# A change to a kernel

A Trainium2 kernel in Tile. Each change is traced through the code before it is run; then its result is given, and at the end why.

## The reference

~~~python
import jax, jax.numpy as jnp
from jax import lax
import numpy as np
D_MODEL = 1024
BATCH = 1
SEQ = 1024
DEPTH = 1
CHUNK = 64
N_META = 16
D_MIX = D_MODEL
D_ATTN = D_MIX // 2
HEAD_DIM = 64
N_HEADS = D_ATTN // HEAD_DIM
D_POOL = D_MIX - D_ATTN
POOL_WINDOWS = (2, 4, 8, 16)
N_POOL_GROUPS = len(POOL_WINDOWS)
POOL_GROUP_DIM = D_POOL // N_POOL_GROUPS
D_IN = 3 * D_ATTN + N_HEADS + D_POOL
D_FF = ((8 * D_MODEL + 3 * 256 - 1) // (3 * 256)) * 256
Q_BLOCK = 128
EPS = 1e-6
kernel_name = "hymba_fox_poolformer_block"
def _rmsnorm(x, w):
    x32 = x.astype(jnp.float32)
    y = x32 * lax.rsqrt(jnp.mean(x32 * x32, axis=-1, keepdims=True) + EPS)
    return (y * w.astype(jnp.float32)).astype(x.dtype)
def _forgetting_attention(q, k, v, cum_logf):
    L = q.shape[2]
    scale = HEAD_DIM ** -0.5
    outs = []
    for q0 in range(0, L, Q_BLOCK):
        q1 = min(q0 + Q_BLOCK, L)
        qb = q[:, :, q0:q1]
        kp = k[:, :, :q1]
        vp = v[:, :, :q1]
        s = jnp.einsum("bhqd,bhkd->bhqk", qb, kp).astype(jnp.float32) * scale
        s = s + (cum_logf[:, :, q0:q1, None] - cum_logf[:, :, None, :q1])
        t_idx = jnp.arange(q0, q1)[:, None]
        s_idx = jnp.arange(q1)[None, :]
        s = jnp.where(s_idx <= t_idx, s, -jnp.inf)
        p = jax.nn.softmax(s, axis=-1).astype(v.dtype)
        outs.append(jnp.einsum("bhqk,bhkd->bhqd", p, vp))
    return jnp.concatenate(outs, axis=2)
def _trailing_mean_minus_self(u, window):
    L = u.shape[1]
    cs = jnp.concatenate([jnp.zeros_like(u[:, :1]), jnp.cumsum(u, axis=1)], axis=1)
    t = jnp.arange(L)
    lo = jnp.maximum(t + 1 - window, 0)
    total = cs[:, 1:] - cs[:, lo]
    count = (t + 1 - lo).astype(jnp.float32)[None, :, None]
    return total / count - u
def _layer(h, norm1_w, w_in, b_fgate, q_norm_w, k_norm_w, w_pool, pool_scale,
           w_out, norm2_w, w_gate, w_up, w_down):
    B, L, _ = h.shape
    n1 = _rmsnorm(h, norm1_w)
    proj = n1 @ w_in.astype(h.dtype)
    q, k, v, fg, u = jnp.split(
        proj, [D_ATTN, 2 * D_ATTN, 3 * D_ATTN, 3 * D_ATTN + N_HEADS], axis=-1)
    q = _rmsnorm(q.reshape(B, L, N_HEADS, HEAD_DIM), q_norm_w).transpose(0, 2, 1, 3)
    k = _rmsnorm(k.reshape(B, L, N_HEADS, HEAD_DIM), k_norm_w).transpose(0, 2, 1, 3)
    v = v.reshape(B, L, N_HEADS, HEAD_DIM).transpose(0, 2, 1, 3)
    log_f = jax.nn.log_sigmoid((fg + b_fgate.astype(fg.dtype)).astype(jnp.float32))
    cum_logf = jnp.cumsum(log_f.transpose(0, 2, 1), axis=-1)
    a_out = _forgetting_attention(q, k, v, cum_logf)
    a_out = a_out.transpose(0, 2, 1, 3).reshape(B, L, D_ATTN)
    u32 = u.astype(jnp.float32)
    pooled = jnp.stack(
        [_trailing_mean_minus_self(u32[..., g * POOL_GROUP_DIM:(g + 1) * POOL_GROUP_DIM], w)
         for g, w in enumerate(POOL_WINDOWS)], axis=2).astype(h.dtype)
    p_out = jnp.einsum("blgc,gcd->blgd", pooled, w_pool.astype(h.dtype)).reshape(B, L, D_POOL)
    p_out = p_out * pool_scale.astype(h.dtype)
    mix = jnp.concatenate([a_out, p_out], axis=-1) @ w_out.astype(h.dtype)
    h = h + mix
    n2 = _rmsnorm(h, norm2_w)
    ffn = (jax.nn.silu(n2 @ w_gate.astype(h.dtype)) * (n2 @ w_up.astype(h.dtype))) @ w_down.astype(h.dtype)
    return h + ffn
def setup_inputs(seed: int = 0) -> dict:
    key = jax.random.key(seed)
    ks = jax.random.split(key, 16)
    x = jax.random.normal(ks[0], (BATCH, SEQ, D_MODEL), jnp.float32)
    meta_tokens = jax.random.normal(ks[1], (N_META, D_MODEL), jnp.float32)
    norm1_w = 1.0 + 0.05 * jax.random.normal(ks[2], (DEPTH, D_MODEL), jnp.float32)
    w_in = jax.random.normal(ks[3], (DEPTH, D_MODEL, D_IN), jnp.float32) * D_MODEL ** -0.5
    w_in = w_in.at[:, :, 3 * D_ATTN:3 * D_ATTN + N_HEADS].multiply(0.1)
    b_fgate = 2.0 + 2.0 * jax.random.uniform(ks[4], (DEPTH, N_HEADS), jnp.float32)
    q_norm_w = 1.0 + 0.05 * jax.random.normal(ks[5], (DEPTH, HEAD_DIM), jnp.float32)
    k_norm_w = 1.0 + 0.05 * jax.random.normal(ks[6], (DEPTH, HEAD_DIM), jnp.float32)
    w_pool = jax.random.normal(ks[7], (DEPTH, N_POOL_GROUPS, POOL_GROUP_DIM, POOL_GROUP_DIM),
                               jnp.float32) * POOL_GROUP_DIM ** -0.5
    pool_scale = 1.0 + 0.1 * jax.random.normal(ks[8], (DEPTH, D_POOL), jnp.float32)
    w_out = jax.random.normal(ks[9], (DEPTH, D_MIX, D_MODEL), jnp.float32) * D_MIX ** -0.5
    norm2_w = 1.0 + 0.05 * jax.random.normal(ks[10], (DEPTH, D_MODEL), jnp.float32)
    w_gate = jax.random.normal(ks[11], (DEPTH, D_MODEL, D_FF), jnp.float32) * D_MODEL ** -0.5
    w_up = jax.random.normal(ks[12], (DEPTH, D_MODEL, D_FF), jnp.float32) * D_MODEL ** -0.5
    w_down = jax.random.normal(ks[13], (DEPTH, D_FF, D_MODEL), jnp.float32) * D_FF ** -0.5
    return {"x": x, "meta_tokens": meta_tokens, "norm1_w": norm1_w, "w_in": w_in,
            "b_fgate": b_fgate, "q_norm_w": q_norm_w, "k_norm_w": k_norm_w,
            "w_pool": w_pool, "pool_scale": pool_scale, "w_out": w_out,
            "norm2_w": norm2_w, "w_gate": w_gate, "w_up": w_up, "w_down": w_down}
def reference(x, meta_tokens, norm1_w, w_in, b_fgate, q_norm_w, k_norm_w, w_pool,
              pool_scale, w_out, norm2_w, w_gate, w_up, w_down):
    B = x.shape[0]
    meta = jnp.broadcast_to(meta_tokens.astype(x.dtype)[None], (B, N_META, D_MODEL))
    h = jnp.concatenate([meta, x], axis=1)
    for layer in range(DEPTH):
        h = _layer(h, norm1_w[layer], w_in[layer], b_fgate[layer], q_norm_w[layer],
                   k_norm_w[layer], w_pool[layer], pool_scale[layer], w_out[layer],
                   norm2_w[layer], w_gate[layer], w_up[layer], w_down[layer])
    return h[:, N_META:]
_drawn_inputs = setup_inputs
def setup_inputs(seed=0):
    import zlib
    import numpy as np
    out = dict(_drawn_inputs(seed))
    spreads = {}
    factors = {'q_norm_w': 6.835, 'k_norm_w': 6.639}
    for name, (base, spread) in spreads.items():
        noise = np.random.default_rng([zlib.crc32(name.encode()), seed]).standard_normal(out[name].shape)
        drawn = base * np.exp(spread * noise) if base else spread * noise
        out[name] = __import__('jax').numpy.asarray(drawn.astype(out[name].dtype))
    for name, factor in factors.items():
        out[name] = (out[name] * factor).astype(out[name].dtype)
    return out
~~~

## The kernel

This version passes the check below. Parts that the changes do not touch are left out, as marked.

~~~python
from contextlib import ExitStack
import concourse.bass as bass
import concourse.tile as tile
from concourse import mybir
from concourse._compat import with_exitstack
FT = mybir.dt.float32
FR = mybir.dt.float32r
AF = mybir.ActivationFunctionType
OP = mybir.AluOpType
AX = mybir.AxisListType
D = 1024
KT = D // 128
META = 16
SEQ = 1024
L = META + SEQ
NH = 8
HD = 64
NP = NH // 2
FF = 2816
NF = FF // 128
ST = 9
EPS = 1e-6
BIG = 1e30
# ... lines 24 to 37 stand in the diff
        return f"{s}_{cnt[0]}"
    def ut(cols, dt=FT, s="u"):
        return U.tile([128, cols], dt, tag="u", bufs=NU, padded_shape=None, name=nm(s))
    def hs(cols, dt=FT, s="h"):
        return U.tile([128, cols], dt, tag="hs", bufs=NHS, name=nm(s))
    def ps(s="ps"):
        return PSP.tile([128, 512], FT, tag="ps", name=nm(s))
    def const(shape, dt, s):
        return U.tile(shape, dt, name=s, bufs=1)
    def f(ap):
        return ap.bitcast(FT)
    mm = nc.tensor.matmul
    V, A, G = nc.vector, nc.scalar, nc.gpsimd
    def table(i):
        A.add_instruction(mybir.InstLoadActFuncSet(name=nc.get_next_instruction_name(), engine=mybir.EngineType.Activation,
                                                   act_func_set_id=i, ins=[], outs=[]))
    onesf = const([128, 128], FT, "onesf")
    G.memset(onesf, 1.0)
    identf = hs(128, FT, "identf")
    G.affine_select(identf, onesf, pattern=[[1, 128]], compare_op=OP.is_equal, fill=0.0, base=0, channel_multiplier=-1)
    ident = const([128, 128], FR, "ident")
    V.tensor_copy(ident, identf)
    ones = const([128, 128], FR, "ones")
    V.tensor_copy(ones, onesf)
    tri = const([128, 128], FT, "tri")
    G.affine_select(tri, onesf, pattern=[[1, 128]], compare_op=OP.is_ge, fill=0.0, base=0, channel_multiplier=-1)
    bones = const([128, 128], FR, "bones")
# ... lines 65 to 73 stand in the diff
    sel = const([16, 8], FT, "sel")
    V.tensor_copy(sel, onesf[:16, :8])
    G.affine_select(sel, sel, pattern=[[1, 8]], compare_op=OP.is_equal, fill=0.0, base=0, channel_multiplier=-1)
    sel2 = hs(8, FT, "sel2")
    G.affine_select(sel2[:16], onesf[:16, :8], pattern=[[1, 8]], compare_op=OP.is_equal, fill=0.0, base=8, channel_multiplier=-1)
    V.tensor_add(sel, sel, sel2[:16])
    n1 = const([128, KT], FT, "n1")
    n2 = const([128, KT], FT, "n2")
    qw = const([128, 1], FT, "qw")
    kw = const([128, 1], FT, "kw")
# ... lines 84 to 86 left out
    def split_w(stage, cols, mk, he, le):
        h, l = mk(cols, FR, "wh"), mk(cols, FR, "wl")
        if he is A:
            A.activation(h, stage, AF.Copy)
        else:
            he.tensor_copy(h, stage)
        le.tensor_tensor(l, stage, f(h), op=OP.subtract)
        return h, l
    def load(src, cols, mk, eng=None):
        t = mk(cols, FT, "wst")
        (eng or nc.sync).dma_start(t, src)
        return t
    def aux(cols, dt=FT, s="ax"):
        return U.tile([128, cols], dt, tag="aux", bufs=NAUX, name=nm(s))
    def rsqrt_newton(g, t, tmp, e1=None):
        (e1 or V).tensor_tensor(tmp, t, g, op=OP.mult)
        V.scalar_tensor_tensor(tmp, tmp, -0.5, g, op0=OP.mult, op1=OP.mult)
        V.scalar_tensor_tensor(g, tmp, 1.5, g, op0=OP.add, op1=OP.mult)
    table(6)
    xh, xl = [], []
# ... lines 107 to 109 left out
    k0_ps = [ps("k0") for _ in CH3]
# ... lines 111 to 117 left out
    for k in range(KT):
        xs = ut(L, FT, "xs")
# ... lines 120 to 143 left out
        W = slice(128 * k, 128 * k + 128)
# ... lines 145 to 158 left out
    V.tensor_scalar(kw, kw, 8.0, None, op0=OP.mult)
# ... lines 160 to 162 left out
    v32 = [ut(1024, FT, "v32") for _ in range(5)]
    rcol = const([128, ST], FT, "rcol")
    def v_mm(j):
        sz = min(128, L - 128 * j)
        T = slice(128 * j, 128 * j + sz)
        p = ps("v")
        for k in range(KT):
            vh, vl = wv[k // 2]
            W = slice(512 * (k % 2), 512 * (k % 2) + 512)
            mm(p[:sz], xh[k][:, T], vh[:, W], start=k == 0, stop=False)
            mm(p[:sz], xh[k][:, T], vl[:, W], start=False, stop=False)
            mm(p[:sz], xl[k][:, T], vh[:, W], start=False, stop=k == KT - 1)
        return p
    def v_evac(j, p):
        sz = min(128, L - 128 * j)
        A.activation(v32[j // 2][:sz, 512 * (j % 2):512 * (j % 2) + 512], p[:sz], AF.Copy, scale=rcol[:sz, j:j + 1])
    vp = v_mm(0)
    acch, accl = split_w(sqacc, L, ut, A, V)
    rb = ut(L, FT, "rb")
    qrow = ut(L, FT, "qrow")
    pc = ps()
    for j in range(ST):
        sz = min(128, L - 128 * j)
# ... lines 186 to 190 left out
    pc2 = pc[:, :2 * ST].rearrange("p (j e) -> p j e", e=2)
    V.tensor_scalar(qcol[:, 0:8], pc2[:, 0:8, 0], 1.0 / D, EPS, op0=OP.mult, op1=OP.add)
    V.tensor_scalar(qcol[:16, 8:9], pc2[:16, 8:9, 0], 1.0 / D, EPS, op0=OP.mult, op1=OP.add)
    A.activation(rcol, qcol, AF.Ln)
    A.activation(rcol, rcol, AF.Exp, scale=-0.5)
    rsqrt_newton(rcol, qcol, rtmp)
    for c, (o, n) in enumerate(CH3):
        p = ps()
        mm(p[:, :n], ones, acch[:, o:o + n], start=True, stop=False)
        mm(p[:, :n], ones, accl[:, o:o + n], start=False, stop=True)
# ... lines 201 to 210 stand in the diff
        A.activation(s, p[:, :n], AF.Square)
        V.tensor_tensor(l, s, f(h), op=OP.subtract)
        def rest():
            p2 = ps("ss")
            mm(p2[:, :n], bones, h, start=True, stop=False)
            mm(p2[:, :n], bones, l, start=False, stop=True)
            t, g, s2 = hs(n, FT, "t"), hs(n, FT, "g"), hs(n, FT, "s2")
# ... lines 218 to 235 stand in the diff
        for j in range(ST):
            sz = min(128, L - 128 * j)
            mm(pz[:sz, 8 * j:8 * j + 8], fgT[:16, 128 * j:128 * j + sz], sel, start=True, stop=True)
        z = hs(72, FT, "z")
        z3 = z.rearrange("p (j h) -> p j h", h=8)
        V.memset(z, 0.0)
        pz3 = pz[:, :72].rearrange("p (j h) -> p j h", h=8)
        V.tensor_tensor(z3[:, 0:8], pz3[:, 0:8], rcol[:, 0:8, None].to_broadcast([128, 8, 8]), op=OP.mult)
        V.tensor_tensor(z3[:16, 8:9], pz3[:16, 8:9], rcol[:16, 8:9, None].to_broadcast([16, 1, 8]), op=OP.mult)
        V.tensor_tensor(z3, z3, bfg[:, None, :].to_broadcast([128, ST, 8]), op=OP.add)
        mn, d = hs(72, FT, "mn"), hs(72, FT, "d")
        V.tensor_scalar(mn, z, 0.0, None, op0=OP.min)
        V.scalar_tensor_tensor(d, mn, 2.0, z, op0=OP.mult, op1=OP.subtract)
        A.activation(d, d, AF.Exp)
        table(5)
        A.activation(d, d, AF.Ln, bias=1.0)
        table(6)
        lf = hs(72, FT, "lf")
        V.tensor_tensor(lf, mn, d, op=OP.subtract)
        yield
        pl, pt = ps("cl"), ps("ct")
# ... lines 257 to 271 left out
        V.scalar_tensor_tensor(ka4[:, :, :, 1:2], c3[:, :, :, None], -1.0, f(ka4)[:, :, :, 0:1], op0=OP.mult, op1=OP.subtract)
        yield
        pk = None
        for j in range(ST):
            sz = min(128, L - 128 * j)
            if j % 4 == 0:
                pk = ps("kt")
            o = 128 * (j % 4)
            nc.tensor.transpose(pk.bitcast(FR)[:32, o:o + sz], kaf[:sz, 32 * j:32 * j + 32], ident[:sz, :sz])
# ... lines 281 to 286 stand in the diff
        v_evac(j - 1, vp)
        vp = vn
        next(gt, None)
        if j == 2:
            A.activation(rb, qrow, AF.Ln)
            A.activation(rb, rb, AF.Exp, scale=-0.5)
# ... lines 293 to 300 stand in the diff
        for k in range(KT):
            W = slice(128 * k, 128 * k + 128)
            mm(p[:, :n], wh[:, W], xh[k][:, o:o + n], start=k == 0, stop=False)
# ... lines 304 to 310 stand in the diff
            w = 1 << i
            lo = 2 * w - 1
# ... lines 313 to 341 stand in the diff
    wps = aux(512, FT, "wps")
# ... lines 343 to 350 stand in the diff
            S = slice(512 * b, 512 * b + 512)
            p = ps("pm")
            mm(p, wph[:, W], ph[:, S], start=True, stop=False)
            mm(p, wpl[:, W], ph[:, S], start=False, stop=False)
            mm(p, wph[:, W], pl[:, S], start=False, stop=True)
            A.activation(h[:, S], p, AF.Copy, scale=psc[:, g:g + 1])
            V.scalar_tensor_tensor(l[:, S], p, psc[:, g:g + 1], f(h)[:, S], op0=OP.mult, op1=OP.subtract)
# ... lines 358 to 410 stand in the diff
        V.tensor_copy(t[:, :, 64:66], onesf[:, 0:8].rearrange("p (a e) -> p a e", e=2))
    heads = {}
    def stack(h):
        q, k = q32[h // 2], k32[h // 2]
# ... lines 415 to 442 stand in the diff
        mp = U.tile([128, 4, 3], FT, tag="mp", bufs=3, name=nm("mp"))
        mparts[h, b] = mp
        G.memset(mp, -3e38)
        steps = []
        for a in range(4):
            i = 4 * b + a
            T = slice(128 * i, 128 * i + 128)
            Ls = META + 128 * (i + 1)
            nch = -(-Ls // 512)
            sizes = {1: [Ls], 2: [Ls // 2] * 2, 3: [348, 346, 346]}[nch]
            o = 0
            for c, n in enumerate(sizes):
                def step(T=T, o=o, n=n, a=a, c=c, last=c == nch - 1):
                    p = ps("s")
                    mm(p[:, :n], Q1[:, T], K1[:, o:o + n], start=True, stop=False)
                    mm(p[:, :n], Q2[0:66, T], K2[0:66, o:o + n], start=False, stop=True)
                    if last:
                        V.tensor_tensor_reduce(p[:, :n], p[:, :n], maskB[:, 512 - n:], 1.0, -3e38, OP.add, OP.max,
                                               accum_out=mp[:, a, c:c + 1])
                    else:
                        V.tensor_reduce(mp[:, a, c:c + 1], p[:, :n], op=OP.max, axis=AX.X)
                steps.append(step)
                o += n
        return steps
    mcount = [0]
    def mt(h, b):
        Q2 = heads[h][1]
        mc = Mc[mcount[0] % 2]
        mcount[0] += 1
        mx = U.tile([128, 4], FT, tag="mx", bufs=3, name=nm("mx"))
        V.tensor_reduce(mx, mparts[h, b], op=OP.max, axis=AX.X)
        V.tensor_scalar(mc[:, :, 66:67], mx[:, :, None], -1.0, None, op0=OP.mult)
        V.scalar_tensor_tensor(mc[:, :, 67:68], mx[:, :, None], -1.0, f(mc)[:, :, 66:67], op0=OP.mult, op1=OP.subtract)
        def fin():
            p = ps("mt")
            for a in range(4):
                nc.tensor.transpose(p.bitcast(FR)[:68, 128 * a:128 * a + 128], mc[:, a, :], ident)
            A.activation(Q2[64:68, 512 * b:512 * b + 512], p[64:68], AF.Copy)
        return fin
    a32 = {}
# ... lines 483 to 580 stand in the diff
    def gu_prep(ft, up):
        s = load((w_up if up else w_g)[ft].rearrange("p k f -> p (k f)"), 1024, aux)
        return split_w(s, 1024, ut, A, G)
    def c_prep(m):
        s = hs(256, FT, "wos")
        nc.sync.dma_start(s, w_out[m, :, 2:4, :].rearrange("p k f -> p (k f)"))
        return split_w(s, 256, hs, A, V)
    wst[0, 0], wst[0, 1] = gu_prep(0, 0), gu_prep(0, 1)
    fill(99)
    g0 = [[ps("gu") for b in range(2)] for u in range(2)]
    def gu0_mm(k):
        W = slice(128 * k, 128 * k + 128)
        for u in range(2):
            wh, wl = wst[0, u]
            for b in range(2):
                S = slice(512 * b, 512 * b + 512)
                p = g0[u][b]
                mm(p, wh[:, W], hwh[k][:, S], start=k == 0, stop=False)
                mm(p, wl[:, W], hwh[k][:, S], start=False, stop=False)
                mm(p, wh[:, W], hwl[k][:, S], start=False, stop=k == KT - 1)
    wc = c_prep(0)
    for m in range(KT):
        wn = c_prep(m + 1) if m + 1 < KT else None
# ... lines 604 to 610 stand in the diff
            V.scalar_tensor_tensor(l[:, S], h2[m][:, S], n2[:, m:m + 1], f(h)[:, S], op0=OP.mult, op1=OP.subtract)
            A.activation(sq[:, S], h2[m][:, S], AF.Square)
        if m == 0:
            acc2 = sq
        else:
            G.tensor_tensor(acc2, acc2, sq, op=OP.add)
        hwh.append(h)
        hwl.append(l)
        if m >= 2:
            gu0_mm(m - 2)
        wc = wn
# ... lines 622 to 635 left out
        A.activation(g, g, AF.Exp, scale=-0.5)
        tmp = ut(SEQ, FT, "tm2")
        rsqrt_newton(g, t, tmp)
    def gu_mm(w, b):
        wh, wl = w
        S = slice(512 * b, 512 * b + 512)
        p = ps("gu")
        for k in range(KT):
            W = slice(128 * k, 128 * k + 128)
# ... lines 645 to 648 left out
    hid = {}
# ... lines 650 to 659 left out
    def up_evac(ft, pu, ts):
        h, l = ut(SEQ, FR, "hh"), ut(SEQ, FR, "hl")
        for b in range(2):
            S = slice(512 * b, 512 * b + 512)
            t = ts[b]
            V.tensor_tensor(t, pu[b], t, op=OP.mult)
            A.activation(h[:, S], t, AF.Copy)
            V.tensor_tensor(l[:, S], t, f(h)[:, S], op=OP.subtract)
        hid[ft] = (h, l)
    def prep_d(fs, m):
        n = 128 * len(fs)
        s = load(w_d[m, :, fs[0]:fs[-1] + 1, :].rearrange("p k f -> p (k f)"), n, hs)
# ... lines 672 to 696 stand in the diff
    up_evac(0, g0[1], gate_evac(0, g0[0]))
    ci = 0
    for ft in range(1, NF):
        pg = pg1 if ft == 1 else [gu_mm(wst[ft, 0], b) for b in range(2)]
        if ft + 1 < NF:
            wst[ft + 1, 0] = gu_prep(ft + 1, 0)
        ts = gate_evac(ft, pg)
        down_now = ci < len(chunks) and ft == chunks[ci][-1] + 1
# ... lines 705 to 711 stand in the diff
            down(chunks[ci], ci == len(chunks) - 1)
            ci += 1
    while ci < len(chunks):
        down(chunks[ci], ci == len(chunks) - 1)
        ci += 1
def kernel(**inputs):
    import numpy as np
    import concourse.bacc as _bacc
# ... lines 720 to 723 left out
    hT = np.concatenate([a["meta_tokens"], a["x"][0]], axis=0).T.reshape(KT, 128, L).transpose(1, 0, 2)
    w_in = a["w_in"][0]
    q, k = cols(w_in[:, 0:512], 4), cols(w_in[:, 512:1024], 4)
    w_qk = np.stack([q, k], axis=1).reshape(8, 128, KT, 128)
# ... lines 728 to 747 left out
    for name, x in arrays.items():
        x = np.ascontiguousarray(x)
        feed[f"in_{name}"] = x
        args.append(nc.dram_tensor(f"in_{name}", x.shape, mybir.dt.from_np(x.dtype), kind="ExternalInput").ap())
    args.append(nc.dram_tensor("outT", (KT, 128, SEQ), FT, kind="ExternalOutput").ap())
# ... lines 753 to 757 left out
~~~

## The check

Each version is built for the chip and then run in the instruction-level simulator with its race detector on. The run must end, and the outputs must be finite and agree with the reference within bounds. A version can fail by a data race, a semaphore race, a deadlock, NaN or inf, wrong values, a read of memory that it has not written, or a refusal by the build. The simulator fills memory that was never written with NaN and refuses most reads of bytes that still belong to an earlier tile. Tile gives a tile its slot at its first write; tiles of one tag take their slots in the order in which the code first writes them, while other ready work may be reordered; a deadlock over slots is found when the kernel is built.

## Change 1, to the kernel above

~~~diff
--- before.py
+++ after.py
@@ -24,14 +24,17 @@
 CH3 = ((0, 348), (348, 346), (694, 346))
 CHQ = ((16, 512), (528, 512))
 FCH = 3
-LA = 2
+LA = 3
+MAXN = {0: (2, 0, 0), 1: (2, 2, 2, 2, 2, 1, 1)}
+SUBV = 3
+FILL = [0] * 8 + [14 / 40] * 8
 @with_exitstack
 def block_kernel(ctx, tc, hT, n1w, w_f, w_v, w_u, w_qk, b_f, qnw, knw, w_pool, pscale, w_out, n2w, w_g, w_up, w_d, outT):
     nc = tc.nc
     U = ctx.enter_context(tc.tile_pool(name="U", bufs=1))
     PSP = ctx.enter_context(tc.tile_pool(name="PSP", bufs=8, space=bass.MemoryType.PSUM))
     ctx.enter_context(tc.manual_schedule())
-    NU, NHS, NAUX = 40, 9, 4
+    NU, NHS, NAUX = 40, 12, 3
     cnt = [0]
     def nm(s):
         cnt[0] += 1
@@ -65,9 +68,11 @@
     G.memset(f(bones), 0.0)
     for i in range(2):
         V.tensor_copy(bones[64 * i:64 * i + 64, 64 * i:64 * i + 64], onesf[64 * i:64 * i + 64, 0:64])
-    maskA = const([128, 128], FT, "maskA")
-    G.memset(maskA, 0.0)
-    G.affine_select(maskA, maskA, pattern=[[1, 128]], compare_op=OP.is_ge, fill=-BIG, base=0, channel_multiplier=-1)
+    maskA = const([128, 128], FR, "maskA")
+    maskf = hs(128, FT, "maskf")
+    G.memset(maskf, 0.0)
+    G.affine_select(maskf, maskf, pattern=[[1, 128]], compare_op=OP.is_ge, fill=-BIG, base=0, channel_multiplier=-1)
+    V.tensor_copy(maskA, maskf)
     maskB = const([128, 512], FT, "maskB")
     G.memset(maskB, 0.0)
     G.affine_select(maskB[:, 384:], maskB[:, 384:], pattern=[[-1, 128]], compare_op=OP.is_ge, fill=-BIG, base=0, channel_multiplier=1)
@@ -201,10 +206,6 @@
         V.tensor_scalar(qrow[:, o:o + n], p[:, :n], 1.0 / D, EPS, op0=OP.mult, op1=OP.add)
     q32, k32 = [None] * NP, [None] * NP
     later = []
-    def run_later():
-        for g in later:
-            g()
-        later.clear()
     def qk_evac(p, n, cols, w, out):
         h, l, s = hs(n, FR, "sqh"), hs(n, FR, "sql"), hs(n, FT, "sq")
         A.activation(h, p[:, :n], AF.Square)
@@ -218,18 +219,24 @@
             V.scalar_tensor_tensor(t, qrow[:, cols], 64.0 * EPS, p2[:, :n], op0=OP.mult, op1=OP.add)
             A.activation(g, t, AF.Ln)
             A.activation(g, g, AF.Exp, scale=-0.5)
-            rsqrt_newton(g, t, s2, G)
-            V.scalar_tensor_tensor(out, p[:, :n], w, g, op0=OP.mult, op1=OP.mult)
+            G.tensor_tensor(s2, t, g, op=OP.mult)
+            def last():
+                V.scalar_tensor_tensor(s2, s2, -0.5, g, op0=OP.mult, op1=OP.mult)
+                V.scalar_tensor_tensor(g, s2, 1.5, g, op0=OP.add, op1=OP.mult)
+                V.scalar_tensor_tensor(out, p[:, :n], w, g, op0=OP.mult, op1=OP.mult)
+            later.append(last)
         later.append(rest)
+    def run_later(now):
+        for g in now:
+            g()
     k32[0] = ut(L, FT, "k32")
     for (o, n), p in zip(CH3, k0_ps):
         qk_evac(p, n, slice(o, o + n), kw, k32[0][:, o:o + n])
-        g = later.pop()
-        vn = v_mm(1) if o == 0 else None
-        if vn is not None:
-            v_evac(0, vp)
-            vp = vn
-        g()
+    vn = v_mm(1)
+    v_evac(0, vp)
+    vp = vn
+    now, later[:] = later[:], []
+    run_later(now)
     KAT = []
     def gates():
         pz = ps("z")
@@ -281,6 +288,11 @@
             if j % 4 == 3 or j == ST - 1:
                 A.activation(KAT[0][:32, 512 * (j // 4):512 * (j // 4) + o + sz], pk[:32, :o + sz], AF.Copy)
         yield
+    order = [("q", 0)] + [(c, i) for i in range(1, NP) for c in "kq"] + [("u", g) for g in (3, 2, 1, 0)]
+    staged = []
+    def load_w(x):
+        c, i = order[x]
+        return load((w_u[i] if c == "u" else w_qk[2 * i + (c == "k")]).rearrange("p k f -> p (k f)"), 1024, aux)
     gt = gates()
     for j in range(2, ST):
         vn = v_mm(j)
@@ -293,8 +305,10 @@
             rtm = ut(L, FT, "rtm")
             rsqrt_newton(rb, qrow, rtm)
         if j == 6:
-            ws = load(w_qk[0].rearrange("p k f -> p (k f)"), 1024, aux)
-            wcur = split_w(ws, 1024, ut, A, V)
+            staged.append(load_w(0))
+        if j == 7:
+            staged.append(load_w(1))
+            wcur = split_w(staged.pop(0), 1024, ut, A, V)
     def proj_mm(w, o, n):
         wh, wl = w
         p = ps("pj")
@@ -304,7 +318,7 @@
             mm(p[:, :n], wl[:, W], xh[k][:, o:o + n], start=False, stop=False)
             mm(p[:, :n], wh[:, W], xl[k][:, o:o + n], start=False, stop=k == KT - 1)
         return p
-    pooled = [None] * 4
+    pooled, late_u, psplit = [None] * 4, [], {}
     def pool(g, u):
         src = u
         for i in range(g + 1):
@@ -313,29 +327,49 @@
             dst = ut(L, FT, "uw")
             G.tensor_tensor(dst[:, lo:], src[:, lo:], src[:, lo - w:L - w], op=OP.add)
             src = dst
-        V.scalar_tensor_tensor(u[:, META:], src[:, META:], 1.0 / (2 << g), u[:, META:], op0=OP.mult, op1=OP.subtract)
         pooled[g] = u[:, META:]
-    order = [("q", 0)] + [(c, i) for i in range(1, NP) for c in "kq"] + [("u", g) for g in (3, 2, 1, 0)]
-    def src_of(c, i):
-        return w_u[i] if c == "u" else w_qk[2 * i + (c == "k")]
+        def last():
+            V.scalar_tensor_tensor(pooled[g], src[:, META:], 1.0 / (2 << g), pooled[g], op0=OP.mult, op1=OP.subtract)
+        late_u.append(last)
     v_evac(ST - 1, vp)
     for x, (c, i) in enumerate(order):
-        if x + 1 < len(order):
-            ws = load(src_of(*order[x + 1]).rearrange("p k f -> p (k f)"), 1024, aux)
-            wnext = split_w(ws, 1024, ut, A, V)
+        if x + 2 < len(order):
+            staged.append(load_w(x + 2))
         if c == "u":
             t = ut(L, FT, "u")
         else:
             t = ut(L if c == "k" else SEQ, FT, c + "32")
             (k32 if c == "k" else q32)[i] = t
+        if x + 1 == len(order):
+            pb = [ps("pj") for _ in CH3]
+            for k in range(KT):
+                W = slice(128 * k, 128 * k + 128)
+                for p, (o, n) in zip(pb, CH3):
+                    mm(p[:, :n], wcur[0][:, W], xh[k][:, o:o + n], start=k == 0, stop=False)
+                    mm(p[:, :n], wcur[1][:, W], xh[k][:, o:o + n], start=False, stop=False)
+                    mm(p[:, :n], wcur[0][:, W], xl[k][:, o:o + n], start=False, stop=k == KT - 1)
+                if k in (1, 3, 5):
+                    g = 3 - k // 2
+                    if late_u:
+                        late_u.pop(0)()
+                    psplit[g] = split_w(pooled[g], SEQ, ut, A, V)
+            for p, (o, n) in zip(pb, CH3):
+                V.tensor_tensor(t[:, o:o + n], p[:, :n], rb[:, o:o + n], op=OP.mult)
+            pool(i, t)
+            break
         for o, n in CHQ if c == "q" else CH3:
             p = proj_mm(wcur, o, n)
-            run_later()
+            if o < 512 and n + o < 600 and x + 1 < len(order):
+                wnext = split_w(staged.pop(0), 1024, ut, A, V)
+            now, later[:] = later[:], []
+            if c == "u" and o > 512 and late_u:
+                late_u.pop(0)()
             if c == "u":
                 V.tensor_tensor(t[:, o:o + n], p[:, :n], rb[:, o:o + n], op=OP.mult)
             else:
                 a = o - META if c == "q" else o
                 qk_evac(p, n, slice(o, o + n), kw if c == "k" else qw, t[:, a:a + n])
+            run_later(now)
         if c == "u":
             pool(i, t)
         wcur = wnext
@@ -343,8 +377,8 @@
     nc.sync.dma_start(wps, w_pool.rearrange("p g f -> p (g f)"))
     wph, wpl = split_w(wps, 512, aux, A, V)
     mixp = [None] * 4
-    for g in (3, 2, 1, 0):
-        ph, pl = split_w(pooled[g], SEQ, ut, A, V)
+    def pool_map(g):
+        ph, pl = psplit[g]
         h, l = ut(SEQ, FR, "mph"), ut(SEQ, FR, "mpl")
         W = slice(128 * g, 128 * g + 128)
         for b in range(2):
@@ -358,53 +392,68 @@
         mixp[g] = (h, l)
     h2 = [None] * KT
     mixa = []
-    def out_mm(mix, wh, wl, half, off):
+    def out_mm(mix, w, half):
         p = ps("o")
         S = slice(512 * half, 512 * half + 512)
         n = len(mix)
         for k, (h, l) in enumerate(mix):
-            W = slice(off + 128 * k, off + 128 * k + 128)
-            mm(p, wh[:, W], h[:, S], start=k == 0, stop=False)
-            mm(p, wl[:, W], h[:, S], start=False, stop=False)
-            mm(p, wh[:, W], l[:, S], start=False, stop=k == n - 1)
+            W = slice(128 * k, 128 * k + 128)
+            mm(p, w[0][:, W], h[:, S], start=k == 0, stop=False)
+            mm(p, w[1][:, W], h[:, S], start=False, stop=False)
+            mm(p, w[0][:, W], l[:, S], start=False, stop=k == n - 1)
         return p
-    def out_prep(k0, k1, m, nm_):
-        n = 128 * (k1 - k0)
-        s = aux(nm_ * n, FT, "wos")
-        for x in range(nm_):
-            nc.sync.dma_start(s[:, n * x:n * x + n], w_out[m + x, :, k0:k1, :].rearrange("p k f -> p (k f)"))
-        return split_w(s, nm_ * n, aux, A, G)
     fill_q = []
+    split_done = []
+    jobs = []
+    def out_load(x):
+        mix_of, ks, m, first = jobs[x]
+        n = 128 * sum(k1 - k0 for k0, k1 in ks)
+        s, o = (hs if n <= 512 else aux)(n, FT, "wos"), 0
+        for k0, k1 in ks:
+            nc.sync.dma_start(s[:, o:o + 128 * (k1 - k0)], w_out[m, :, k0:k1, :].rearrange("p k f -> p (k f)"))
+            o += 128 * (k1 - k0)
+        if first:
+            h2[m] = ut(SEQ, FT, "h2")
+            nc.sync.dma_start(h2[m], hT[:, m, META:])
+        return s
+    def out_split(s):
+        n = s.shape[1]
+        if n > 512:
+            return split_w(s, n, aux, A, G)
+        t = aux(2 * n, FR, "wo")
+        h, l = t[:, :n], t[:, n:]
+        A.activation(h, s, AF.Copy)
+        G.tensor_tensor(l, s, f(h), op=OP.subtract)
+        return h, l
+    wo = {}
     def fill(n):
-        while n and fill_q:
-            fill_q.pop(0)()
+        while n and fill_q and fill_q[0][0] <= len(split_done):
+            fill_q.pop(0)[1]()
             n -= 1
-    def out_fill(mix_of, k0, k1, first):
-        n = 128 * (k1 - k0)
-        nm_ = 1024 // n
-        st = {}
-        for m in range(KT):
-            for b in range(2):
-                def job(m=m, b=b):
-                    if m % nm_ == 0 and b == 0:
-                        st["w"] = st.pop("next", None) or out_prep(k0, k1, m, nm_)
-                    if first and b == 0:
-                        h2[m] = ut(SEQ, FT, "h2")
-                        nc.sync.dma_start(h2[m], hT[:, m, META:])
-                    p = out_mm(mix_of(), *st["w"], b, n * (m % nm_))
-                    S = slice(512 * b, 512 * b + 512)
-                    V.tensor_tensor(h2[m][:, S], p, h2[m][:, S], op=OP.add)
-                fill_q.append(job)
+    def out_job(x, b, p=None):
+        mix_of, ks, m, first = jobs[x]
+        if b == 0:
+            if x not in wo:
+                wo[x] = out_split(out_load(x))
+            if x + 1 < len(jobs):
+                wo[x + 1] = out_load(x + 1)
+        p = out_mm(mix_of(), wo[x], b) if p is None else p
+        S = slice(512 * b, 512 * b + 512)
+        V.tensor_tensor(h2[m][:, S], p, h2[m][:, S], op=OP.add)
+        if b == 1:
+            wo.pop(x)
+            if x + 1 < len(jobs):
+                wo[x + 1] = out_split(wo[x + 1])
+    def out_fill(need, mix_of, ks, ms, first):
+        for m in ms:
+            x = len(jobs)
+            jobs.append((mix_of, ks, m, first))
+            fill_q.extend([(need, lambda x=x: out_job(x, 0)), (need, lambda x=x: out_job(x, 1))])
     vhb = []
     for i in range(2):
-        o = 64 * (1 - i)
-        parts = []
-        for t, nj in ((ut(1024, FR, "vh"), 4), (ut(1024, FR, "vh"), 4), (const([16, 256], FR, f"vhx{i}"), 1)):
-            t = t.rearrange("p (j c) -> p j c", c=256)
-            G.memset(f(t), 0.0)
-            V.tensor_copy(t[:, :, o:o + 64], onesf[:t.shape[0], None, 0:64].to_broadcast([t.shape[0], nj, 64]))
-            parts.append(t)
-        vhb.append(parts)
+        vhb.append([ut(192 * nj, FR, "vh").rearrange("p (j c) -> p j c", c=192) for nj in (5, 4)])
+        for t, nj in zip(vhb[i], (5, 4)):
+            V.tensor_copy(t[:, :, 64:128], onesf[:, None, 0:64].to_broadcast([128, nj, 64]))
     Mc = [const([128, 4, 68], FR, f"Mc{i}") for i in range(2)]
     for t in Mc:
         G.memset(f(t), 0.0)
@@ -415,28 +464,45 @@
         dma = nc.sync.dma_start
         T, B = slice(0, 64), slice(64, 128)
         R, O = (T, B) if h % 2 == 0 else (B, T)
-        Q1, Q2 = ut(SEQ, FR, "Q1"), ut(SEQ, FR, "Q2")
-        K1, K2 = ut(L, FR, "K1"), ut(L, FR, "K2")
-        G.memset(f(Q2)[64:68], 1.0)
-        dma(f(K2)[64:68], f(KAT[0])[4 * h:4 * h + 4])
-        A.activation(K1[R], k[R], AF.Copy)
-        A.activation(Q1[R], q[R], AF.Copy)
-        dma(f(K2)[T], f(K1)[R])
-        if h % 2:
-            dma(f(K1)[T], f(K1)[B])
-        dma(f(Q1)[O], f(Q1)[R])
-        V.tensor_tensor(Q2[T], q[R], f(Q1)[R], op=OP.subtract)
-        V.tensor_tensor(K1[B], k[R], f(K1)[R], op=OP.subtract)
-        heads[h] = (Q1, Q2, K1, K2)
+        t = []
+        def start():
+            t.extend([ut(SEQ, FR, "Q1"), ut(SEQ, FR, "Q2"), ut(L, FR, "K1"), ut(L, FR, "K2")])
+            dma(f(t[1])[64:66], f(KAT[0])[4 * h + 2:4 * h + 4, :SEQ])
+            dma(f(t[3])[64:68], f(KAT[0])[4 * h:4 * h + 4])
+        def kc(o, n):
+            C = slice(o, o + n)
+            A.activation(t[2][R, C], k[R, C], AF.Copy)
+            dma(f(t[3])[T, C], f(t[2])[R, C])
+            if h % 2:
+                dma(f(t[2])[T, C], f(t[2])[B, C])
+        def qc(o, n):
+            C = slice(o, o + n)
+            A.activation(t[0][R, C], q[R, C], AF.Copy)
+            dma(f(t[0])[O, C], f(t[0])[R, C])
+        def ql(o, n):
+            C = slice(o, o + n)
+            V.tensor_tensor(t[1][T, C], q[R, C], f(t[0])[R, C], op=OP.subtract)
+        def kl(o, n):
+            C = slice(o, o + n)
+            V.tensor_tensor(t[2][B, C], k[R, C], f(t[2])[R, C], op=OP.subtract)
+            if o:
+                heads[h] = tuple(t)
+        bg.extend([start, lambda: kc(0, 520), lambda: kc(520, 520), lambda: qc(0, 512), lambda: qc(512, 512),
+                   lambda: ql(0, 512), lambda: kl(0, 520), lambda: ql(512, 512), lambda: kl(520, 520)])
     def vsplit(h):
-        o, vb = 64 * (h % 2), vhb[h % 2]
-        for j in range(0, ST, 2):
-            sz = min(128, L - 128 * j)
-            nj = 2 if j + 1 < ST else 1
-            src = v32[j // 2].rearrange("p (a c) -> p a c", c=512)[:sz, 0:nj, 64 * h:64 * h + 64]
-            t, J = vb[j // 4], slice(j % 4, j % 4 + nj)
-            A.activation(t[:sz, J, o:o + 64], src, AF.Copy)
-            G.tensor_tensor(t[:sz, J, 128 + o:128 + o + 64], src, f(t)[:sz, J, o:o + 64], op=OP.subtract)
+        for j, a, e in ((0, 0, 2), (2, 0, 2), (4, 0, 1), (5, 1, 2), (6, 0, 2), (8, 0, 1)):
+            def piece(j=j, a=a, e=e):
+                sz = min(128, L - 128 * j)
+                src = v32[j // 2].rearrange("p (a c) -> p a c", c=512)[:sz, a:e, 64 * h:64 * h + 64]
+                t, J = vhb[h % 2][j // 5], slice(j % 5, j % 5 + e - a)
+                A.activation(t[:sz, J, 0:64], src, AF.Copy)
+                G.tensor_tensor(t[:sz, J, 128:192], src, f(t)[:sz, J, 0:64], op=OP.subtract)
+            bg.append(piece)
+    bg = []
+    def background(n):
+        while n and bg:
+            bg.pop(0)()
+            n -= 1
     mparts = {}
     def mx_steps(h, b):
         Q1, Q2, K1, K2 = heads[h]
@@ -483,98 +549,196 @@
     def sp_steps(h, b):
         Q1, Q2, K1, K2 = heads[h]
         vb = vhb[h % 2]
-        js = [j for j in range(ST) if 128 * j - META < 512 * (b + 1)]
+        last_j = 4 if b == 0 else ST - 1
         state = {}
-        P = {}
-        def front(j):
-            sz = min(128, L - 128 * j)
+        def cols_of(j):
             lo = 128 * j - META - 512 * b
-            c0 = max(lo, 0)
-            n = 512 - c0
-            T = slice(128 * j, 128 * j + sz)
-            F = slice(512 * b + c0, 512 * b + 512)
+            return lo, max(lo, 0)
+        def front(js, g):
             p = ps("st")
-            mm(p[:sz, :n], K1[:, T], Q1[:, F], start=True, stop=False)
-            mm(p[:sz, :n], K2[:68, T], Q2[:68, F], start=False, stop=True)
-            x0 = c0 - lo
-            nx = min(n, 128 - x0)
-            if nx > 0:
-                V.tensor_tensor(p[:sz, :nx], p[:sz, :nx], maskA[:sz, x0:x0 + nx], op=OP.add)
-            ph, p32, pl = hs(512, FR, "ph"), hs(512, FT, "p32"), hs(512, FR, "pl")
-            A.activation(p32[:sz, :n], p[:sz, :n], AF.Exp)
-            V.tensor_copy(ph[:sz, :n], p32[:sz, :n])
-            V.tensor_tensor(pl[:sz, :n], p32[:sz, :n], f(ph)[:sz, :n], op=OP.subtract)
-            P[j] = (ph, pl, sz, c0, n)
-        def back(j):
-            if j == 0:
+            p32 = ut(512, FT, "p32")
+            g["p32"], g["parts"] = p32, []
+            o = 0
+            for j in js:
+                sz = min(128, L - 128 * j)
+                lo, c0 = cols_of(j)
+                n = 512 - c0
+                T, F = slice(128 * j, 128 * j + sz), slice(512 * b + c0, 512 * b + 512)
+                x0 = c0 - lo
+                nx = min(n, 128 - x0)
+                mm(p[:sz, o:o + n], K1[:, T], Q1[:, F], start=True, stop=False)
+                if nx > 0:
+                    mm(p[:sz, o:o + nx], ident[:sz, :sz], maskA[:sz, x0:x0 + nx], start=False, stop=False)
+                mm(p[:sz, o:o + n], K2[:68, T], Q2[:68, F], start=False, stop=True)
+                if g["parts"] and g["parts"][-1][0] == sz:
+                    g["parts"][-1][2] = o + n
+                else:
+                    g["parts"].append([sz, o, o + n])
+                o += n
+            for sz, o0, o1 in g["parts"]:
+                A.activation(p32[:sz, o0:o1], p[:sz, o0:o1], AF.Exp)
+        def mid(g, sub):
+            ph, pl, p32 = hs(512, FR, "ph"), hs(512, FR, "pl"), g["p32"]
+            g["P"] = ph, pl
+            for sz, o0, o1 in g["parts"]:
+                V.tensor_copy(ph[:sz, o0:o1], p32[:sz, o0:o1])
+                sub.tensor_tensor(pl[:sz, o0:o1], p32[:sz, o0:o1], f(ph)[:sz, o0:o1], op=OP.subtract)
+        def back(js, g):
+            if js[0] == 0:
                 state["pv"] = ps("pv")
             pv = state["pv"]
-            ph, pl, sz, c0, n = P.pop(j)
-            last = j == js[-1]
-            mm(pv[:, c0:], vb[j // 4][:sz, j % 4, 0:128], ph[:sz, :n], start=j == 0, stop=False)
-            mm(pv[:, c0:], vb[j // 4][:sz, j % 4, 128:256], ph[:sz, :n], start=False, stop=False)
-            mm(pv[:, c0:], vb[j // 4][:sz, j % 4, 0:128], pl[:sz, :n], start=False, stop=last)
-        def end():
+            ph, pl = g["P"]
+            o = 0
+            for j in js:
+                sz = min(128, L - 128 * j)
+                lo, c0 = cols_of(j)
+                n = 512 - c0
+                v = vb[j // 5][:sz, j % 5]
+                mm(pv[:, c0:], v[:, 0:128], ph[:sz, o:o + n], start=j == 0, stop=False)
+                mm(pv[:64, c0:], v[:, 128:192], ph[:sz, o:o + n], start=False, stop=False)
+                mm(pv[:, c0:], v[:, 0:128], pl[:sz, o:o + n], start=False, stop=j == last_j)
+                o += n
+        N, Dn = slice(0, 64), slice(64, 128)
+        def end_a():
             pv = state["pv"]
-            e = h % 2
-            N, Dn = slice(64 * e, 64 * e + 64), slice(64 * (1 - e), 64 * (1 - e) + 64)
+            r = state["r"] = ut(512, FT, "r")
+            A.activation(r[Dn], pv[Dn], AF.Ln)
+            A.activation(r[Dn], r[Dn], AF.Exp, scale=-1.0)
+        def end_b():
+            pv, r = state["pv"], state["r"]
             if h % 2 == 0 and b == 0:
                 a32[h // 2] = ut(SEQ, FT, "a32")
-            r, t = hs(512, FT, "r"), hs(512, FT, "rt")
-            A.activation(r[Dn], pv[Dn], AF.Ln)
-            A.activation(r[Dn], r[Dn], AF.Exp, scale=-1.0)
-            V.tensor_tensor(t[Dn], pv[Dn], r[Dn], op=OP.mult)
-            V.scalar_tensor_tensor(t[N], t[Dn], 2.0, r[Dn], op0=OP.subtract, op1=OP.mult)
-            V.scalar_tensor_tensor(a32[h // 2][N, 512 * b:512 * b + 512], pv[N], -1.0, t[N], op0=OP.mult, op1=OP.mult)
+            V.tensor_tensor(pv[Dn], pv[Dn], r[Dn], op=OP.mult)
+            V.scalar_tensor_tensor(r[N], pv[Dn], 2.0, r[Dn], op0=OP.subtract, op1=OP.mult)
+            E = slice(64 * (h % 2), 64 * (h % 2) + 64)
+            V.scalar_tensor_tensor(a32[h // 2][E, 512 * b:512 * b + 512], pv[N], -1.0, r[N], op0=OP.mult, op1=OP.mult)
             if h % 2 and b:
-                mixa.append(split_w(a32[h // 2], SEQ, ut, A, G))
-        return [lambda j=j: front(j) for j in js], [lambda j=j: back(j) for j in js], end
+                mh, ml = ut(SEQ, FR, "mh"), ut(SEQ, FR, "ml")
+                mixa.append((mh, ml))
+                for S in (slice(0, 512), slice(512, 1024)):
+                    def piece(S=S):
+                        A.activation(mh[:, S], a32[h // 2][:, S], AF.Copy)
+                        G.tensor_tensor(ml[:, S], a32[h // 2][:, S], f(mh)[:, S], op=OP.subtract)
+                        if S.start:
+                            split_done.append(h)
+                    bg.append(piece)
+        groups = ((0,), (1,), (2, 3, 4)) if b == 0 else ((0,), (1,), (2,), (3,), (4,), (5,), (6, 7, 8))
+        out = []
+        for x, js in enumerate(groups):
+            g = {}
+            out.append((lambda js=js, g=g: front(js, g), lambda sub, g=g: mid(g, sub), lambda js=js, g=g: back(js, g),
+                        (end_a, end_b) if x == len(groups) - 1 else None))
+        return out
     units = [(h, b) for h in range(NH) for b in range(2)]
-    out_fill(lambda: mixp, 4, 8, True)
-    out_fill(lambda: mixa[0:2], 0, 2, False)
+    out_fill(0, lambda: mixp, ((4, 8),), range(0, 8), True)
+    out_fill(2, lambda: mixa[0:2], ((0, 2),), range(0, 8), False)
+    wo[0] = out_split(out_load(0))
+    for g in (3, 2, 1):
+        pool_map(g)
+    late_u.pop(0)()
+    psplit[0] = split_w(pooled[0], SEQ, ut, A, V)
+    held = []
+    def out_part(p, w, b, ks, last):
+        S = slice(512 * b, 512 * b + 512)
+        for k in ks:
+            W = slice(128 * k, 128 * k + 128)
+            h, l = mixp[k]
+            mm(p, w[0][:, W], h[:, S], start=k == 3, stop=False)
+            mm(p, w[1][:, W], h[:, S], start=False, stop=False)
+            mm(p, w[0][:, W], l[:, S], start=False, stop=last)
+    for b in range(2):
+        held.append(ps("o"))
+        out_part(held[b], wo[0], b, (3, 2, 1), False)
     stack(0)
+    pool_map(0)
+    background(4)
+    for b in range(2):
+        out_part(held[b], wo[0], b, (0,), True)
+        fill_q.pop(0)
+        out_job(0, b, held[b])
+        background(3)
     vsplit(0)
-    fill(3)
+    for _ in range(7):
+        fill(1)
+        background(2)
+    stack(1)
     for s in mx_steps(*units[0]):
         s()
+        background(2)
     fin = mt(*units[0])
-    fill(1)
+    fill(7)
     fin()
-    quota = [0.0]
+    ahead = units[1:]
+    mq, fins, ready = [], [], {units[0]}
+    step, share = 0, 0.0
+    def max_next(k):
+        while k:
+            if not mq:
+                if not ahead or ahead[0][0] not in heads:
+                    return
+                u = ahead.pop(0)
+                mq.extend((u, x) for x in mx_steps(*u))
+            u, x = mq.pop(0)
+            x()
+            if not mq:
+                fins.append((u, mt(*u), step))
+            k -= 1
+    def finish(age):
+        while fins and fins[0][2] <= step - age:
+            u, g, _ = fins.pop(0)
+            g()
+            ready.add(u)
+    behind, mids, ends = [], [], []
+    def drain(to):
+        while len(behind) > to:
+            g, e = behind.pop(0)
+            for m in mids:
+                m(V)
+            mids.clear()
+            g()
+            if e:
+                e[0]()
+                ends.append(e[1])
     for n, (h, b) in enumerate(units):
-        if b == 0 and h + 1 < NH:
+        while (h, b) not in ready:
+            if any(u == (h, b) for u, _, _ in fins):
+                finish(0)
+            else:
+                max_next(1)
+        if b == 0 and 0 < h < NH - 1:
             stack(h + 1)
         if b == 1 and h + 1 < NH:
+            background(99)
             vsplit(h + 1)
-        mxs = mx_steps(*units[n + 1]) if n + 1 < len(units) else []
-        fronts, backs, end = sp_steps(h, b)
-        nf, done, fin, fin_at = len(fronts), 0, None, 0
-        span = max(1, nf - 1)
-        total_fill = (12 if n < 8 else 13) / 8
-        share = total_fill / 2
-        for x in range(nf):
-            fronts[x]()
-            if x >= LA:
-                backs[x - LA]()
-            want = min(len(mxs), -(-len(mxs) * (x + 1) // span))
-            while done < want:
-                mxs[done]()
-                done += 1
-            if done == len(mxs) and fin is None and mxs:
-                fin, fin_at = mt(*units[n + 1]), x
-            quota[0] += share / nf
-            if quota[0] >= 1:
+        for x, (front, mid, back, end) in enumerate(sp_steps(h, b)):
+            step += 1
+            front()
+            now, ends[:] = ends[:], []
+            for m in mids:
+                m(V if step % SUBV == 0 else G)
+            mids[:] = [mid]
+            finish(2)
+            max_next(MAXN[b][x])
+            for e in now:
+                e()
+            behind.append((back, end))
+            if len(behind) > LA:
+                g, e = behind.pop(0)
+                g()
+                if e:
+                    e[0]()
+                    ends.append(e[1])
+            background(3)
+            share += FILL[n]
+            while share >= 1:
                 fill(1)
-                quota[0] -= 1
-        quota[0] += total_fill - share
-        for x in range(nf - LA, nf):
-            if x == nf - 1 and fin:
-                fin()
-            backs[x]()
-            if quota[0] >= 1:
-                fill(1)
-                quota[0] -= 1
-        end()
+                share -= 1
+    while behind:
+        drain(len(behind) - 1)
+        fill(1)
+    for e in ends:
+        e()
+    background(99)
     hwh, hwl = [], []
     acc2 = None
     wst = {}
@@ -604,7 +768,7 @@
         h, l = ut(SEQ, FR, "hwh"), ut(SEQ, FR, "hwl")
         sq = ut(SEQ, FT, "sq2")
         for b in range(2):
-            p = out_mm(mixa[2:4], *wc, b, 0)
+            p = out_mm(mixa[2:4], wc, b)
             S = slice(512 * b, 512 * b + 512)
             V.tensor_tensor(h2[m][:, S], p, h2[m][:, S], op=OP.add)
             A.activation(h[:, S], h2[m][:, S], AF.Copy, scale=n2[:, m:m + 1])
@@ -672,25 +836,44 @@
         return split_w(s, n, hs, A, G)
     wd = {}
     def down(fs, last):
+        def part(m, b, p, xs):
+            S = slice(512 * b, 512 * b + 512)
+            w = wd[fs[0], m]
+            for x in xs:
+                W = slice(128 * x, 128 * x + 128)
+                h, l = hid[fs[x]]
+                mm(p, w[0][:, W], h[:, S], start=x == 0, stop=False)
+                mm(p, w[1][:, W], h[:, S], start=False, stop=False)
+                mm(p, w[0][:, W], l[:, S], start=False, stop=x == len(fs) - 1)
+        n = len(fs)
+        held = {}
         for m in range(KT):
-            w = wd.pop((fs[0], m), None) or prep_d(fs, m)
-            if m + 1 < KT:
-                wd[fs[0], m + 1] = prep_d(fs, m + 1)
+            for d in range(0, 2):
+                if m + d < KT and (fs[0], m + d) not in wd:
+                    wd[fs[0], m + d] = prep_d(fs, m + d)
+            if last and m == 0:
+                for b in range(2):
+                    held[0, b] = ps("d")
+                    part(0, b, held[0, b], range(n - 1))
+                for b in range(2):
+                    held[1, b] = ps("d")
+                    part(1, b, held[1, b], range(n - 1))
             for b in range(2):
                 S = slice(512 * b, 512 * b + 512)
-                p = ps("d")
-                for x, ft in enumerate(fs):
-                    W = slice(128 * x, 128 * x + 128)
-                    h, l = hid[ft]
-                    mm(p, w[0][:, W], h[:, S], start=x == 0, stop=False)
-                    mm(p, w[1][:, W], h[:, S], start=False, stop=False)
-                    mm(p, w[0][:, W], l[:, S], start=False, stop=x == len(fs) - 1)
+                p = held.pop((m, b), None)
+                if p is None:
+                    p = ps("d")
+                    part(m, b, p, range(n))
+                else:
+                    part(m, b, p, range(n - 1, n))
                 V.tensor_tensor(h2[m][:, S], p, h2[m][:, S], op=OP.add)
                 if last:
                     nc.sync.dma_start(outT[m][:, S], h2[m][:, S])
+            wd.pop((fs[0], m))
         for ft in fs:
             hid.pop(ft)
-    chunks = [list(range(i, min(i + FCH, NF))) for i in range(0, NF, FCH)]
+    chunks = [list(range(i, i + FCH)) for i in range(0, NF - FCH - 1, FCH)]
+    chunks.append(list(range(chunks[-1][-1] + 1, NF)))
     wst[1, 1] = gu_prep(1, 1)
     pg1 = [gu_mm(wst[1, 0], b) for b in range(2)]
     norm2()
@@ -705,7 +888,7 @@
         pu = [gu_mm(wst[ft, 1], b) for b in range(2)]
         if ft + 1 < NF:
             wst[ft + 1, 1] = gu_prep(ft + 1, 1)
-        if down_now:
+        if down_now or ft == NF - 1:
             wd[chunks[ci][0], 0] = prep_d(chunks[ci], 0)
         up_evac(ft, pu, ts)
         if down_now:
~~~

### Trace

1. Hunks in order.
- Constants: `LA` 2→3, `MAXN`, `SUBV`, `FILL` new. `NHS` 9→12, `NAUX` 4→3.
- `maskA` becomes FR, filled through `maskf` in tag hs.
- `qk_evac` gains a second deferred stage `last`. The k0 evacuation is regrouped around `v_mm(1)`.
- Weights for the projections are staged two ahead in aux (`staged`).
- The final u projection runs k-outer over three banks, and `late_u` and `psplit` are new.
- Output jobs: `out_load`, `out_split`, `out_job`, gated by `split_done`.
- `vhb` is repacked to 192 columns per block, in 5+4 blocks, without memset.
- `stack` and `vsplit` are cut into `bg` pieces.
- `sp_steps` groups key blocks, masks by matmul, and splits into front/mid/back/end_a/end_b.
- New driver with `max_next`, `finish`, `drain`.
- `down` holds four banks open in the last chunk, which now has 4 entries.

2. Space. hs slots are 2048 B: +3 gives +6144. aux slots are 4096 B: −1 gives −4096. The removed `vhx{i}` constants `[16, 256]` held 1024 B each, −2048. The net is 0, and `maskA` keeps its 512 B. The largest ut is still `L`=1040 columns (vhb 960, 768), the largest aux 1024 (`aux(2 * n)` with n=512), and the largest hs 512 (`prep_d` with four blocks). The total is unchanged.

3. k0 evacuation, PSUM. Live banks: 3 `k0_ps`, `vp`, `vn` = 5. `run_later(now)` runs three `rest`, each with a transient `ss`. The three k0 banks now stay until `last` runs at the first projection. In the gates, `pl` and `pt` give 3+1+2 = 6, or 7 with the next `vn`. The limit of 8 holds for the printed lines.

4. k0, hs. Three evacuations leave h,l each: 6, peak 7. Each `rest` frees two, takes three, then drops t. Six tiles (g, s2) stay through `gates`. Printed gate tiles peak at z, mn, d = 3, giving 9; then mn, d, lf = 9. Lines 257 to 271 are left out; up to six gate tiles fit in 12.

5. Steady projections. At chunk i, `now` is [rest(i−1), last(i−2)]. Banks: p(i), p(i−1), p(i−2), ss = 4. hs peak is 7. `last` closes over its own call's p, w, g, out, so no late binding. `run_later(now)` still runs in the u3 chunks, which drain q3 completely: rest and last in the first, last in the second.

6. Staging. j=6 loads order 0, j=7 loads 1 and splits 0. At x the load is x+2 and the split is x+1. The test `o < 512 and n + o < 600` is met once per projection: 528 for q, 348 for k/u; (348,346) gives 694. Two aux are live. `wps`, `wph`, `wpl` then make 3. wps dies, and `wo[0]` makes 3 again. `wo[1]` is loaded into hs only after `pool_map(0)`, where `wph`/`wpl` end. Aux loads in the left-out early lines cannot be counted.

7. u path. last3 runs in u2's (694) chunk, last2 in u1's, last1 at k=1 of u0. The splits at k=1,3,5 take g=3,2,1, each after its own `last`. g=0 is finished by `late_u.pop(0)()` before `psplit[0]`. `lo` reaches 15, and reads start at META=16, so all are written.

8. ut at the u phase: xh/xl 16, v32 5, q/k 8, KAT 1, rb 1 = 31. u1 adds u3, u2, src2, u1 and two weight pairs: 39. In u0 the k-outer loop frees xh[k], xl[k] as it goes, so the splits fit.

9. ut before attention. v32 5, q/k 8, KAT 1, vhb 4, mixp 8, head 0 four = 30. Jobs 0 to 8 have loaded h2[0..5]: 36. `stack(1)` inside the five max steps adds four: 40 exactly. Does the next h2 overflow? `background(2)` five times runs all nine pieces, so q32[0] and k32[0] die: 38. `fill(7)` adds h2[6], h2[7]: 40. Its end frees mixp: 32. No 41st tile appears.

10. Main loop ut. At h=2: v32 5, q/k 6, KAT, vhb 4, heads 8, h2 8 = 32; with mh/ml 2, a32 1, p32 2, r 1, at most 38. Each later pair trades two q/k for two mixa. hs: ph/pl for three groups = 6 plus a staged weight. PSUM: st, pv, one max or mt, one fill; all fit.

11. Stack bytes. Previously Q2 rows 64:68 were memset to one. Now rows 64:66 come from KAT rows 4h+2..4h+3. K2[66:68], the same rows, must multiply the negated maxima in Q2[66:68], so they must be ones; their writing line is left out. The max matmul reads only `Q2[0:66]`, so unwritten rows 66:68 are untouched until `fin` writes 64:68. For odd h both K1 DMAs read the B half before `kl` overwrites it in program order.

12. vhb. Does any read meet unwritten bytes? Pieces 0,2,4 fill blocks 0..4; 5,6,8 fill 0,1..2,3. Block 3 of the second tile has rows :16 written, and `back` reads `[:sz]` with sz=16. Ones sit in 64:128. The matmuls read 0:128 and 128:192, all written. vsplit(h+1) overwrites head h−1's tile at (h,1), when `behind` holds exactly the three (h,0) groups. This closes.

13. Front grouping. j=2,3,4 (b=0) give n=272+144+16 = 432 columns. Each j runs start..stop before the next. The Trainium skill's PSUM page says `first_mm` clears bits, not data, over the bank; the finished columns therefore survive. For b=1, j=8 makes its own 16-row part, so Exp never reads unwritten rows. The mask product `ident.T @ maskA` puts −1e30 at query < key; x0=16, nx=112 for j=0 matches the old indices. Zero times −1e30 is zero, so no NaN.

14. PV. The j=0 group starts over all 512 columns. Rows 0:64 get vh and vl terms, rows 64:128 the sum. `end_b` forms (d·r−2)·r, then −pv·that: the Newton reciprocal as before. Each V instruction has one PSUM input, which the PSUM page requires. `mid` on G touches only SBUF. The output at `E` restores the odd half.

15. Driver. Can `while (h, b) not in ready` spin? heads[h+1] is finished by `background(99)` at (h,1), so `max_next` always progresses. Can a third `mt` overwrite one of two `Mc` before its `fin`? Units need 5 or 9 steps; at most two per loop step run, `finish(2)` clears old ones, and catch-up stops at its own unit. At most two are pending.

16. Jobs. Two held, seven, and seven make the 16 mixp jobs. The rest need `split_done` of 2, appended after h=3's second piece. `out_part` starts at k=3 and stops at k=0 in its own bank. The final `background(99)` precedes `mixa[2:4]`.

17. Down. chunks: 0..17 in threes, then 18..21. At ft=21 ci=6, so the prefetch is right. The held parts use m=0,1, both in `wd`; four banks; x=0 starts and x=3 stops. hid peaks at 4 pairs, as before.

18. Weighing. No printed line fails. The tightest accesses are the ut count of exactly 40, closed by the release of q32[0]/k32[0] in `stack(1)`, and the six hs tiles held through partly unseen gates. A slot deadlock in the unseen part is the leading residual risk. The forecast is a pass.

Verdict before the run: it passes the check (chance of passing: 83 in 100).

### Result

The version passed the check.

## Why change 1 passed

A near version gave wrong values:

~~~text
output 0 (1, 1024, 1024): relative error 6.831e-02 (under 2e-2 is asked for); farthest at (0, 61, 107): 0.6270853877067566 for -1.1640124320983887
~~~

From that version to this one:

~~~diff
--- before.py
+++ after.py
@@ -404,4 +404,5 @@
         return p
     fill_q = []
+    split_done = []
     jobs = []
     def out_load(x):
@@ -427,6 +428,6 @@
     wo = {}
     def fill(n):
-        while n and fill_q:
-            fill_q.pop(0)()
+        while n and fill_q and fill_q[0][0] <= len(split_done):
+            fill_q.pop(0)[1]()
             n -= 1
     def out_job(x, b, p=None):
@@ -444,9 +445,9 @@
             if x + 1 < len(jobs):
                 wo[x + 1] = out_split(wo[x + 1])
-    def out_fill(mix_of, ks, ms, first):
+    def out_fill(need, mix_of, ks, ms, first):
         for m in ms:
             x = len(jobs)
             jobs.append((mix_of, ks, m, first))
-            fill_q.extend([lambda x=x: out_job(x, 0), lambda x=x: out_job(x, 1)])
+            fill_q.extend([(need, lambda x=x: out_job(x, 0)), (need, lambda x=x: out_job(x, 1))])
     vhb = []
     for i in range(2):
@@ -619,4 +620,6 @@
                         A.activation(mh[:, S], a32[h // 2][:, S], AF.Copy)
                         G.tensor_tensor(ml[:, S], a32[h // 2][:, S], f(mh)[:, S], op=OP.subtract)
+                        if S.start:
+                            split_done.append(h)
                     bg.append(piece)
         groups = ((0,), (1,), (2, 3, 4)) if b == 0 else ((0,), (1,), (2,), (3,), (4,), (5,), (6, 7, 8))
@@ -628,6 +631,6 @@
         return out
     units = [(h, b) for h in range(NH) for b in range(2)]
-    out_fill(lambda: mixp, ((4, 8),), range(0, 8), True)
-    out_fill(lambda: mixa[0:2], ((0, 2),), range(0, 8), False)
+    out_fill(0, lambda: mixp, ((4, 8),), range(0, 8), True)
+    out_fill(2, lambda: mixa[0:2], ((0, 2),), range(0, 8), False)
     wo[0] = out_split(out_load(0))
     for g in (3, 2, 1):
~~~

The easiest break is an output job that takes `mixa[0:2]` before the second head pair is split. The slice then silently yields one pair, and `out_mm` closes its group with `n = len(mix)`.

The 16 `mixp` half-jobs are gone before the main loop (2 held, 7, 7). `FILL` adds 14/40 per step from n=8, so the third step of (4, 0) reaches 1.05 and calls `fill(1)`. With `LA = 3`, that step has only just popped the last group of (3, 1). Its `end_b`, which appends the second `mixa` entry, runs in the first step of (4, 1).

In the near version that call therefore ran job m=0, b=0 with heads 0 to 3 reduced to heads 0 and 1. The message fits: the farthest point, position 61 and channel 107, lies in queries 0 to 511 and channels 0 to 127.

The line `while n and fill_q and fill_q[0][0] <= len(split_done)` now refuses that call, since 2 <= 1 is false. In (4, 1), six `vsplit` pieces precede the two split pieces, so `background(3)` reaches the eighth in the third step. The share is then 1.10 and the fill is admitted. The refused job is made up by the fills after the loop, the three drain fills and then `fill(99)`. The rule comes from the code: a deferred read of a growing Python list must follow its appends.

On a chip. No chip run of this version is shown, and a pass in the simulator leaves that open.

The trace in hindsight. The forecast was right. Step 16 decided it: it counted 2 + 7 + 7 = 16 `mixp` half-jobs and named the `split_done` gate of 2, set after h=3's second piece. It did not work out that the first fractional fill falls before that append, and step 18 ranked the ut count of 40 and the hs tiles above it.

The recounts agree: 0 net bytes, 432 columns, 5 and 9 max steps, last chunk 18 to 21.

Steps 3, 4, 6 and 11 rested partly on left-out lines. The pass settles the doubts about gate slots and early aux loads, since a deadlock over slots is found when the kernel is built, and the one about the ones in KAT for the simulator only.

To carry over. When work is queued as closures that slice a list still being filled, step the schedule to the first call and compare it with the step where the needed append and its deferred writes are emitted. A short slice gives finite wrong sums here, not an error.
